# A change to a kernel

A Trainium2 kernel in raw Bass. Each change is traced through the code before it is run; then its result is given, and at the end why.

## The inputs

From the reference program:

~~~python
D_MODEL = 1024
BATCH = 1
SEQ = 1024
DEPTH = 1
MLA_HEADS = 8
QK_NOPE = 64
QK_ROPE = 32
V_HEAD = 64
Q_LORA = 256
KV_LORA = 128
ROPE_THETA = 10000.0
Q_BLOCK = 128
MLA_WIDTH = MLA_HEADS * V_HEAD
RWKV_HEADS = 8
RWKV_HEAD = 64
RWKV_WIDTH = RWKV_HEADS * RWKV_HEAD
DECAY_LORA = 64
A_LORA = 64
GATE_LORA = 128
GN_EPS = 64e-5
N_BRANCHES = 2
MIX_WIDTH = MLA_WIDTH + RWKV_WIDTH
FFN_HIDDEN = 2816
CONV_WIDTH = 3
NORM_EPS = 1e-6
MLA_COLS = Q_LORA + KV_LORA + QK_ROPE
RWKV_COLS = 3 * RWKV_WIDTH + A_LORA + 2 * DECAY_LORA + 2 * GATE_LORA
GATE_COLS = N_BRANCHES * D_MODEL
IN_COLS = MLA_COLS + RWKV_COLS + GATE_COLS
GLA_HEADS = 4
GLA_DK = 64
GLA_DV = 128
GLA_QK_WIDTH = GLA_HEADS * GLA_DK
GLA_WIDTH = GLA_HEADS * GLA_DV
GATE_RANK = 16
GATE_NORMALIZER = 16.0
CHUNK = 64
CONV_WIDTH_2 = D_MODEL // 2
CONV_GROUPS = 8
CONV_K = 3
MIX_WIDTH_2 = GLA_WIDTH + CONV_WIDTH_2
D_FF = int(math.ceil(8 * D_MODEL / 3 / 256) * 256)
COL_Q = GLA_QK_WIDTH
COL_K = GLA_QK_WIDTH
def setup_inputs(seed=0):
    out = dict(first_inputs(seed))
    for name, value in second_inputs(seed + 1).items():
        if name != "x":
            out[name + "_2"] = value
    return out
def setup_inputs(seed=0):
    import zlib
    import numpy as np
    out = dict(_drawn_inputs(seed))
    spreads = {}
    factors = {'q_a_norm_g': 8.0,
     'kv_a_norm_g': 8.0,
     'qn_norm_g': 8.0,
     'qr_norm_g': 8.0,
     'kn_norm_g': 8.0,
     'kr_norm_g': 8.0,
     'w2': 57.617,
     'ln_x_b': 14.53,
     'ffn_conv_b': 4.086,
     'b_gate_2': 8.0,
     'gla_norm_g_2': 24.45,
     'norm2_g_2': 5.06,
     'norm_f_g_2': 8.028,
     'a0': 6.959,
     'k_k': 5.621,
     'k_a': 5.123,
     'ln_x_g': 5.934,
     'norm_ffn_g': 2.739}
    for name, (base, spread) in spreads.items():
        noise = np.random.default_rng([zlib.crc32(name.encode()), seed]).standard_normal(out[name].shape)
        drawn = base * np.exp(spread * noise) if base else spread * noise
        out[name] = __import__('jax').numpy.asarray(drawn.astype(out[name].dtype))
    for name, factor in factors.items():
        out[name] = (out[name] * factor).astype(out[name].dtype)
    return out
~~~

## The kernel

This version passes the check below. Parts that the changes do not touch are left out, as marked.

~~~python
from contextlib import ExitStack
import math
import numpy as np
import concourse.bass as bass
from concourse import mybir
F32 = mybir.dt.float32
FR = mybir.dt.float32r
I32 = mybir.dt.int32
ACT = mybir.ActivationFunctionType
ALU = mybir.AluOpType
AX = mybir.AxisListType
P = 128
# ... lines 13 to 54 left out
        self.sems, self.value, self.frees, self.place, self.before, self.ends = {}, {}, {}, {}, {}, {}
# ... lines 56 to 65 left out
    def at(self, name, *key):
        if self.counting:
            return None, 1
        name, key = self.same.get((name, key), (name, key))
        return self.sems[name], self.value[name, key]
# ... lines 71 to 75 left out
    def dma(self, name, *key):
        return self.mark(name, key, 16)
# ... lines 78 to 98 left out
    def wait_ge(self, sem, value):
        if sem is not None and self.seen.get(id(sem), 0) < value:
            self.seen[id(sem)] = value
            self.e.wait_ge(sem, value)
    def sig(self, name, *key, frees=None):
        self.now = (name, key)
        if frees is not None and self.plan.counting:
            self.plan.frees.setdefault(frees, []).append(self.now)
        return self.plan.mark(name, key, 1)
# ... lines 108 to 162 left out
def v3(ap, k):
    return ap.rearrange("p (a b) -> p a b", a=k)
# ... lines 165 to 168 left out
def program(nc, a, out):
    ctx = ExitStack()
    with ctx:
        plan = Plan(nc, ctx)
        at, end, dma = plan.at, plan.end, plan.dma
        def region(st, name, n, dt=F32):
            return st.enter_context(nc.sbuf_tensor(name, [P, n], dt))[:, :]
        X, W, W1 = region(ctx, "X", 8192), region(ctx, "W", 4096), region(ctx, "W1", 2052)
        CS = region(ctx, "CS", len(CONST) * P + len(HALF) * 64 + 18)
        PC = region(ctx, "PC", sum(n for _, n in PCOLS))
        SM, OTB = region(ctx, "SM", 1024), region(ctx, "OTB", 512)
        room = ExitStack()
        HT, AR, EX = [region(room, n, w) for n, w in (("HT", 8192), ("AR", 22528), ("EX", 4096))]
# ... lines 182 to 195 left out
        ps = ctx.enter_context(nc.psum_tensor("ps", [P, 8, 512], F32))
        cst = {n: CS[:, i * P:(i + 1) * P] for i, n in enumerate(CONST)}
# ... lines 198 to 212 left out
        HT3, HH3, HL3 = v3(HT, 8), v3(HH, 8), v3(HL, 8)
# ... lines 214 to 222 left out
        GST = [W1[:, 512 * i:512 * i + 512] for i in range(4)]
        def take(pe, *key, n=1, banks=BANKS):
            b = plan.next_place(banks, key, n)[1]
            for tok in plan.releases(key):
                pe.wait_ge(*tok)
            return b
        def bank(*key):
            return plan.place.get(key, BANKS[0])[1]
# ... lines 231 to 242 left out
        def mm(pe, o, l, r, start, stop, lax=False):
            if lax:
                return pe.e.matmul(o, l, r, start=start, stop=stop, skip_group_check=True)
            return pe.e.matmul(o, l, r, start=start, stop=stop)
        def tr(pe, o, i):
            return pe.e.transpose(o, i, ident)
        def cp(e, o, x):
            return e.e.activation(o, x, ACT.Copy)
        def tt(e, o, x, y, op):
            return e.e.tensor_tensor(o, x, y, op)
        def ts(e, o, x, s1, s2, o1, o2):
            if s2 is None:
                return e.e.tensor_scalar(o, x, s1, None, o1)
            return e.e.tensor_scalar(o, x, s1, s2, o1, o2)
# ... lines 257 to 275 left out
        def norm1_pe(pe):
            pe.wait_ge(*at("dma_cst", "all"))
            for t in range(NT):
                for h in range(2):
                    b = take(pe, "norm1", t, h)
                    pe.wait_ge(*at("ve_norm1", "xs", t))
                    for j in range(4):
                        i = tr(pe, ps[:, b, j * P:(j + 1) * P], TN[t % 2][:, (4 * h + j) * P:(4 * h + j + 1) * P])
                    i.then_inc(*pe.sig("pe_norm1", t, h))
        def norm1_ve(ve):
            ve.wait_ge(*at("dma_cst", "all"))
            for t in range(NT):
                ss, xs = sm(t, 1), TN[t % 2]
                ve.wait_ge(*at("ae_norm1", "sq", t))
                ts(ve, ss, ss, 1.0 / D, EPS, ALU.mult, ALU.add).then_inc(*ve.sig("ve_norm1", "ms", t))
                ve.wait_ge(*at("ae_norm1", "rms", t))
                ve.e.reciprocal(ss, ss).then_inc(*ve.sig("ve_norm1", "rs", t))
                ve.wait_ge(*at("ve_norm1", "rs", t))
                ts(ve, xs, xt(t), ss, None, ALU.mult, None).then_inc(*ve.sig("ve_norm1", "xs", t))
# ... lines 295 to 353 left out
        def mla_pe(pe):
# ... lines 355 to 362 left out
            for t in range(NT):
                b = take(pe, "mct", t)
                pe.wait_ge(*at("ve_mla", "mcn", 2))
                for j in range(3):
                    x = tr(pe, ps[:, b, j * P:(j + 1) * P], MC3[:, t, j * P:(j + 1) * P])
# ... lines 368 to 380 left out
            for h in range(8):
                s = h % 2
                for n in range(2):
                    for g in range(2):
# ... lines 385 to 388 left out
                        for j in range(4):
                            t = 4 * g + j
                            x = tr(pe, ps[0:96, b, j * P:(j + 1) * P], K96[s][:, t, :] if n else Q4[:, t, h, :])
# ... lines 392 to 407 left out
        def mla_ve(ve):
# ... lines 409 to 411 left out
            for i, (lo, hi) in enumerate(MPARTS):
                red(ve, SSM[:, i, :], SQM3[:, :, lo:hi]).then_inc(*ve.sig("ve_mla", "ss", i))
            for i, (lo, hi) in enumerate(MPARTS):
                ve.wait_ge(*at("ve_mla", "ss", i))
                ts(ve, SSM[:, i, :], SSM[:, i, :], 1.0 / (hi - lo), EPS, ALU.mult,
                   ALU.add).then_inc(*ve.sig("ve_mla", "ms", i))
            ve.wait_ge(*at("ae_mla", "rms"))
            ve.e.reciprocal(sm(16, 24), sm(16, 24)).then_inc(*ve.sig("ve_mla", "rs"))
            ve.wait_ge(*at("ve_mla", "rs"))
            for i, (lo, hi) in enumerate(MPARTS):
                tt(ve, MC3[:, :, lo:hi], MC3[:, :, lo:hi], bl(SSM[:, i, :], hi - lo),
                   ALU.mult).then_inc(*ve.sig("ve_mla", "mcn", i))
            for t in range(NT):
# ... lines 425 to 428 left out
                ts(ve, CKT[:, t * P:(t + 1) * P], ps[:, b, 256:384], pc["g_kva"], None, ALU.mult,
# ... lines 430 to 445 left out
            for i, w in enumerate((64, 32, 64)):
                z = sm(64 + 64 * i, 64)
                ts(ve, z, z, 1.0 / w, EPS, ALU.mult, ALU.add).then_inc(*ve.sig("ve_mla", "hms", i))
# ... lines 449 to 466 left out
            for h in range(8):
                for n, dst in enumerate((HQT[h % 2], HKT[h % 2])):
# ... lines 469 to 474 left out
        def angles_ve(ve):
# ... lines 476 to 483 left out
            ts(ve, TMP, ANG, 1.0 / (2 * math.pi), magic, ALU.mult, ALU.add).then_inc(*ve.sig("ve_mla", "turns", 0))
            ve.wait_ge(*at("ve_mla", "turns", 0))
            ts(ve, TMP, TMP, -magic, None, ALU.add, None).then_inc(*ve.sig("ve_mla", "turns", 1))
            ve.wait_ge(*at("ve_mla", "turns", 1))
            for i, c in enumerate((c1, c2, 2 * math.pi - c1 - c2)):
                stt(ve, ANG, TMP, -c, ANG, ALU.mult, ALU.add).then_inc(*ve.sig("ve_mla", "ang", 1 + i))
                ve.wait_ge(*at("ve_mla", "ang", 1 + i))
            ts(ve, ANG, ANG, lim, -lim, ALU.min, ALU.max).then_inc(*ve.sig("ve_mla", "ang", "sin"))
# ... lines 492 to 494 left out
            ts(ve, TMP, TMP, -1.0, math.pi / 2, ALU.mult, ALU.add).then_inc(*ve.sig("ve_mla", "ang", "cos"))
        def mla_ae(ae):
            for t in range(NT):
                ae.wait_ge(*at("pe_mla", "mc", t))
                cp(ae, MC3[:, t, :], ps[:, bank("mc", t), 0:416]).then_inc(*ae.sig("ae_mla", "mc", t, frees=("mc", t)))
# ... lines 500 to 506 left out
            for t in range(NT):
                for hh in range(2):
                    ae.wait_ge(*at("pe_mla", "q", t, hh))
                    cp(ae, Q3[:, t, hh * 384:(hh + 1) * 384], ps[:, bank("q", t, hh), 0:384]).then_inc(
# ... lines 511 to 521 left out
            for h in range(8):
                for n, dst in enumerate((HQT[h % 2], HKT[h % 2])):
# ... lines 524 to 526 left out
                    cp(ae, dst[:, 512:1024], ps[0:96, bank("hT", h, n, 1), :]).then_inc(
# ... lines 528 to 543 left out
        def mla_sp(sp):
            gates_sp(sp, 0, 14)
            for h in range(8):
                for n, src in enumerate((HQT[h % 2], HKT[h % 2])):
# ... lines 548 to 565 left out
        def shift_pe(pe):
            mla_over(pe)
            for ft in range(16):
# ... lines 569 to 578 left out
                if 1 <= ft < 13:
                    for g in range(2):
                        b = take(pe, "uT", ft - 1, g)
                        pe.wait_ge(*at("ve_rw", "u", ft - 1))
                        for j in range(4):
                            x = tr(pe, ps[:, b, j * P:(j + 1) * P], U2[(ft - 1) % 2][:, (4 * g + j) * P:(4 * g + j + 1) * P])
                        x.then_inc(*pe.sig("pe_rw", "uT", ft - 1, g))
        def shift_ae(ae):
            mla_over(ae)
            for ft in range(16):
# ... lines 589 to 591 left out
                for h in range(2):
                    ae.wait_ge(*at("pe_rw", "proj", ft, h))
                    cp(ae, RAW[s][0:n, 1 + 512 * h:513 + 512 * h], ps[0:n, bank("rw", ft, h), :]).then_inc(
# ... lines 595 to 599 left out
                if 1 <= ft < 13:
                    for g in range(2):
                        ae.wait_ge(*at("pe_rw", "uT", ft - 1, g))
                        cp(ae, U3[:, 4 * g:4 * g + 4, (ft - 1) * P:ft * P], v3(ps[:, bank("uT", ft - 1, g), :], 4)).then_inc(
# ... lines 604 to 609 left out
        def shift_ve(ve):
# ... lines 611 to 613 left out
            ts(ve, C0, C0, -1.0, 1.0, ALU.mult, ALU.add).then_inc(*ve.sig("ve_rw", "c0"))
# ... lines 615 to 629 left out
        def shift_sp(sp):
            mla_over(sp)
            for i, (dst, src) in enumerate(((KKB, a["k_k"][0:1, :]), (KAB, a["k_a"][0:1, :]), (RKB, a["r_k"][0:1, :]),
# ... lines 633 to 639 left out
        rw_d, o_d, oa_d, g_d = a["rw_d"], a["o_d"], a["oa_d"], a["g_d"]
# ... lines 641 to 647 left out
        def prep_pe(pe):
            gates_pe(pe, 14, 16)
            pe.wait_ge(*at("dma_rows", "all"))
            for t in range(NT):
# ... lines 652 to 658 left out
                for d, sg in enumerate((sgf, sgb)):
# ... lines 660 to 677 left out
        def prep_ve(ve):
# ... lines 679 to 691 left out
            ts(ve, RN, RN, 1e-12, None, ALU.max, None).then_inc(*ve.sig("ve_rw", "rnmax"))
# ... lines 693 to 695 left out
            ts(ve, RN, RN, -1.0, None, ALU.mult, None).then_inc(*ve.sig("ve_rw", "rnneg"))
# ... lines 697 to 737 left out
            ve.close("prep", "ve")
        def prep_ge(ge):
            gates_ge(ge, 14, 16)
            for t in range(NT):
                aa, k2, kkn, bb, sgf, sgb, tm = WB[t % 2]
                ge.wait_ge(*at("ve_rw", "bb", t))
                ge.wait_ge(*at("ve_rw", "k2", t))
                ge.wait_ge(*at("ae_rw", "sig", t, "b"))
                for j, src in enumerate((U3[:, t, 0:512], k2, U3[:, t, 1024:1536], kkn, bb, sgf, sgb)):
                    x = ge.e.dma_start(rw_d[t, j], src)
                    if j < 6:
                        x.then_inc(*dma(f"dma_st{t % 2}", t, j))
                    else:
                        x.then_inc(*dma(f"dma_st{t % 2}", t))
                gates_ge(ge, 16 + 2 * t, 18 + 2 * t)
        def prep_sp(sp):
            gates_sp(sp, 14, 32)
        def prep_over(e):
            for g in ("pe", "ve", "ae"):
                e.wait_ge(*end("prep", g))
            e.wait_ge(*at("dma_st0", 6))
            e.wait_ge(*at("dma_st1", 7))
            for i in range(4):
                e.wait_ge(*at(f"dma_gst{i}", 28 + i))
        AQT = [HT[0:96, 2048 * i:2048 * i + 1024] for i in range(2)]
# ... lines 763 to 775 stand in the diff
                    yield
# ... lines 777 to 784 stand in the diff
        def att_sp(sp):
            def load(h):
                x = h % 2
# ... lines 788 to 801 stand in the diff
                    x = mm(pe, ps[:, b + j, :], AQT[h % 2][:, q * P:(q + 1) * P], AKT[h % 2][:, j * 512:(j + 1) * 512],
                           True, True)
                x.then_inc(*pe.sig("pe_att", "sc", i))
# ... lines 805 to 828 stand in the diff
                m, nb = sm(256 + i % 4, 1), sm(264 + i % 4, 1)
                b = bank("sc", i)
                ve.wait_ge(*at("pe_att", "sc", i))
# ... lines 832 to 858 stand in the diff
                ae.wait_ge(*at("ve_att", "nmax", i))
                if i >= 2:
                    ae.wait_ge(*at("pe_att", "pT", i - 2, 1))
                ae.e.activation(APB[i % 2], ps[:, b:b + 2, :].rearrange("p a b -> p (a b)"), ACT.Exp,
                                bias=sm(264 + i % 4, 1), scale=SCALE,
                                accum_out=sm(272 + i % 4, 1)).then_inc(*ae.sig("ae_att", "p", i, frees=("sc", i)))
# ... lines 865 to 882 stand in the diff
        ROWS = slice(0, 64), slice(64, 128)
        def scan_memory(d):
            left = [[r, 0] for r in ([AR[:, 0:14336], EX], [X, AR[:, 16384:22528], W])[d]]
            def part(n):
                for x in left:
                    if x[0].shape[1] - x[1] >= n:
                        x[1] += n
                        return x[0][:, x[1] - n:x[1]]
                raise RuntimeError("no room")
            def heads(n):
                return part(n).rearrange("p (h n) -> p h n", h=4)
            def pair(n):
                return part(512 if n == 2 else 256 * n).rearrange("p (a h n) -> p a h n", a=n, h=4)
            c = Scan()
            c.M4 = part(2048).rearrange("p (h c n) -> p h c n", h=4, c=4)
            c.ART = part(1024).rearrange("p (q c n) -> p q c n", q=4, c=2)
            c.BT, c.KT = v3(part(512), 4), v3(part(512), 4)
            c.E = [part(512) for _ in range(3)]
            c.Rt, c.Kt, c.Bt, c.At = c.E[0], c.E[1], part(512), part(512)
            c.r, c.k2, c.kkn, c.bb, c.sg = [part(512) for _ in range(5)]
            c.vb = [part(512) for _ in range(2)]
            c.An, c.G1, c.G2 = [heads(256) for _ in range(3)]
            c.D1, c.D2, c.D4 = [pair(2) for _ in range(3)]
            c.D8, c.XA, c.XB = [heads(256) for _ in range(3)]
# ... lines 907 to 913 stand in the diff
            c.dN, c.dT, c.g1, c.g2 = [cst[n] for n in (("DL", "DU", "G1L", "G2L") if d == 0 else ("DU", "DL", "G1U", "G2U"))]
            return c
        SC = [scan_memory(d) for d in range(2)]
        MU, VR = sm(620, 128), sm(748, 128)
        def tile_of(d, i):
            return i if d == 0 else 7 - i
        def hv(b, n=512):
            return v3(ps[:, b, 0:n], 4)
        def two(b):
            return ps[:, b, :].rearrange("p (a h n) -> p a h n", a=2, h=4)
        def by_parity(b):
            return ps[:, b:b + 2, 0:P].rearrange("p j (q n) -> p j q n", q=2)
        def even_odd(ap):
            return ap.rearrange("p (q j) n -> p j q n", j=2)
        STEPS = 13
        def scan_sp(sp, d):
            c = SC[d]
            def load(i):
                t = tile_of(d, i)
                for dst, j in ((c.sg, 5 + d), (c.r, 0), (c.k2, 1), (c.kkn, 3)):
                    sp.e.dma_start(dst, rw_d[t, j]).then_inc(*dma(f"dma_ld{d}", i, j))
                sp.e.dma_start(c.bb, rw_d[t, 4]).then_inc(*dma(f"dma_ld{d}", i))
                if i >= 2:
                    sp.wait_ge(*at(f"pe_s{d}", "S", i - 2, 1))
                sp.e.dma_start(c.vb[i % 2], rw_d[t, 2]).then_inc(*dma(f"dma_v{d}{i % 2}", i))
            for i in range(8):
# ... lines 940 to 952 left out
                sp.e.dma_start(o_d[d, tile_of(d, i)], c.OB).then_inc(*dma(f"dma_o{d}", i))
        def scan_pe(pe, d):
            c, PEs, VEs, AEs, GEs = SC[d], f"pe_s{d}", f"ve_s{d}", f"ae_s{d}", f"ge_s{d}"
            src, dst = ROWS[d], ROWS[1 - d]
            def diag(b, c0, lhs, rhs):
                for h in range(4):
                    for js in ROWS:
                        x = mm(pe, ps[js, b, c0 + 64 * h:c0 + 64 * h + 64], lhs[js, h, :], rhs[js, h, :], True, True)
                return x
            def kinds(i, u, q):
                p = 2 * u + q
                bs = [take(pe, PEs, "M", i, u, 2 * q + j) for j in range(2)]
                for c0, lhs in ((0, c.BT), (256, c.KT)):
                    for j, rows in enumerate(ROWS):
# ... lines 967 to 970 left out
            for i in range(8):
# ... lines 972 to 976 left out
                for n, x_ in enumerate((c.At, c.Rt, c.Bt, c.Kt)):
# ... lines 978 to 982 left out
                    for p in range(4):
                        x = tr(pe, ps[:, b, p * P:(p + 1) * P], x_[:, p * P:(p + 1) * P])
                    x.then_inc(*pe.sig(PEs, "T", i, n))
                yield
                for u in range(2):
                    b = take(pe, PEs, "An", i, u, n=2)
                    pe.wait_ge(*at(VEs, "T", i, 2))
                    for q in range(2):
                        p = 2 * u + q
                        for js in ROWS:
                            for n in range(2):
                                for j, rows in enumerate(ROWS):
# ... lines 995 to 1030 left out
                    for h in range(4):
                        for js in ROWS:
# ... lines 1033 to 1079 left out
                    for h in range(4):
                        for js in ROWS:
# ... lines 1082 to 1094 left out
                    for q in range(2):
                        z = slice(64 * q, 64 * q + 64)
                        for n in range(2):
                            for j, rows in enumerate(ROWS):
# ... lines 1099 to 1104 left out
        def state(pe, c, b, u, kind):
            for q in range(2):
                for j, rows in enumerate(ROWS):
                    mm(pe, ps[:, b + j, 64 * q:64 * q + 64], c.ART[rows, 2 * u + q, kind, :], c.SS[rows, 2 * u + q, :],
                       q == 0, False, lax=True)
        def rows_by(pe, b, h, lhs, rhs, last):
            for js in ROWS:
                x = mm(pe, ps[js, b + h % 2, 64 * (h // 2):64 * (h // 2) + 64], lhs[:, js], rhs, False, last, lax=True)
            return x
        def scan_ve(ve, d):
            c, PEs, VEs, AEs, GEs = SC[d], f"pe_s{d}", f"ve_s{d}", f"ae_s{d}", f"ge_s{d}"
            src, dst = ROWS[d], ROWS[1 - d]
# ... lines 1117 to 1124 left out
            for i in range(8):
# ... lines 1126 to 1141 left out
                for u in range(2):
                    b = bank(PEs, "An", i, u)
                    ve.wait_ge(*at(PEs, "An", i, u))
                    for n, mask in enumerate((c.dN, c.dT)):
# ... lines 1146 to 1182 left out
                    st, g = c.SS[:, 2 * u:2 * u + 2, :], G4[:, d, i, 2 * u:2 * u + 2]
# ... lines 1184 to 1189 left out
                o3 = v3(c.OB, 8)
# ... lines 1191 to 1193 left out
                ts(ve, mu, mu, 1.0 / 64, None, ALU.mult, None).then_inc(*ve.sig(VEs, "mu", i))
# ... lines 1195 to 1198 left out
        def scan_ae(ae, d):
            c, PEs, VEs, AEs, GEs = SC[d], f"pe_s{d}", f"ve_s{d}", f"ae_s{d}", f"ge_s{d}"
            src, dst = ROWS[d], ROWS[1 - d]
            def copy(o, x, nm, i, u):
                ae.wait_ge(*at(PEs, nm, i, u))
                cp(ae, o, x).then_inc(*ae.sig(AEs, nm, i, u, frees=(PEs, nm, i, u)))
            for i in range(8):
# ... lines 1206 to 1212 left out
                cp(ae, c.ART[:, :, 1, :], hv(bank(PEs, "T", i, 1))).then_inc(*ae.sig(AEs, "T", i, 1, frees=(PEs, "T", i, 1)))
                ae.wait_ge(*at(PEs, "T", i, 3))
                cp(ae, c.KT, hv(bank(PEs, "T", i, 3))).then_inc(*ae.sig(AEs, "T", i, 3, frees=(PEs, "T", i, 3)))
                yield
                for u in range(2):
# ... lines 1218 to 1242 left out
                    copy(even_odd(v3(c.OB[:, u * 256:(u + 1) * 256], 4)), by_parity(bank(PEs, "O", i, u)), "O", i, u)
                    yield
        def scan_ge(ge, d):
            c, PEs, VEs, AEs, GEs = SC[d], f"pe_s{d}", f"ve_s{d}", f"ae_s{d}", f"ge_s{d}"
            ge.e.memset(c.SS, 0.0).then_inc(*ge.sig(GEs, "S0"))
            for i in range(8):
# ... lines 1249 to 1263 left out
                ge.wait_ge(*at(VEs, "om", i))
                tt(ge, v3(c.E[2], 8), v3(c.OB, 8), v3(c.OB, 8), ALU.mult).then_inc(*ge.sig(GEs, "o2", i))
        LG, LB_ = W1[:, 0:512], W1[:, 512:1024]
        G2 = [W1[:, 1024:1536], W1[:, 1536:2048]]
        GT = [HT[:, 4096 + 512 * i:4608 + 512 * i] for i in range(4)]
        WO = [HT[:, 6144 + 512 * i:6656 + 512 * i] for i in range(4)]
        OAT3 = v3(HT[:, 0:4096], 4)
        OF = [X[:, 0:4096], X[:, 4096:8192]]
        VV = AR[:, 0:4096]
        SQT = AR[:, 6144:10240]
        OBT3 = v3(AR[:, 10240:14336], 4)
        GS = [UL[2], UL[3]]
        TY = [W1[:, 512 * i:512 * i + 512] for i in range(4)]
        def mix(k, n):
            o = AR[:, 16384 + 1024 * k:17408 + 1024 * k] if k < 6 else EX[:, 1024 * (k - 6):1024 * (k - 5)]
            return o[:, n]
        def half(h):
            return slice(512 * h, 512 * h + 512)
        def outa_sp(sp):
            def load(n):
                if n >= 4:
                    sp.wait_ge(*at("pe_mix", "a", 2 * (n - 4) + 1))
                sp.e.dma_start(WO[n % 4], a["w_o"][n][:, 0:512]).then_inc(*dma(f"dma_wo{n % 4}", n))
            def gate(i):
                if i >= 4:
                    sp.wait_ge(*at("ve_mix", "a", i - 4))
# ... lines 1290 to 1296 stand in the diff
            sp.e.dma_start(G2[0], a["g2"][0:128, :]).then_inc(*dma("dma_ln", 2))
            sp.e.dma_start(G2[1], a["g2"][128:256, :]).then_inc(*dma("dma_ln", "all"))
            for n in range(3):
                load(n)
            for i in range(3):
                gate(i)
            yield
            for n in range(8):
                if n + 3 < 8:
                    load(n + 3)
                for h in range(2):
                    if 2 * n + h + 3 < 16:
                        gate(2 * n + h + 3)
                    yield
        def outa_pe(pe):
            yield
            for n in range(8):
                w3 = v3(WO[n % 4], 4)
                for h in range(2):
                    b = take(pe, "outa", n, h)
                    pe.wait_ge(*at(f"dma_wo{n % 4}", n))
                    pe.wait_ge(*at("dma_oat", 0))
                    for k in range(4):
                        x = mm(pe, ps[:, b, :], w3[:, k, :], OAT3[:, k, half(h)], k == 0, k == 3)
                    x.then_inc(*pe.sig("pe_mix", "a", 2 * n + h))
# ... lines 1322 to 1360 left out
        def gn_pe(pe):
            for t in range(NT):
# ... lines 1363 to 1369 left out
                for p in range(4):
                    x = tr(pe, ps[:, b, p * P:(p + 1) * P], SQT[:, 512 + 512 * (t % 2) + p * P:640 + 512 * (t % 2) + p * P])
# ... lines 1372 to 1399 left out
        def var_ve(ve):
            ts(ve, VR, VR, 1.0 / 64, GN_EPS, ALU.mult, ALU.add).then_inc(*ve.sig("ve_mix", "var0"))
# ... lines 1402 to 1406 left out
        def gn_ae(ae):
            for t in range(NT):
                yield
                ae.wait_ge(*at("pe_mix", "gT", t))
                cp(ae, OBT3[:, :, t * P:(t + 1) * P], v3(ps[:, bank("gnT", t), :], 4)).then_inc(
# ... lines 1412 to 1424 left out
        def outb_sp(sp):
# ... lines 1426 to 1429 left out
            for h in range(2):
                for n in range(8):
                    if n >= 4:
                        sp.wait_ge(*at("ve_mix", "ty", h, n - 4))
                    elif h:
# ... lines 1435 to 1465 left out
        def outb_ae(ae):
            for h in range(2):
                for n in range(8):
                    ae.wait_ge(*at("ve_mix", "sum", h, n))
                    cp(ae, HL3[:, n, half(h)], mix(n, half(h))).then_inc(*ae.sig("ae_mix", "hi", h, n))
# ... lines 1471 to 1504 left out
            def take(self):
                if self.made == self.used:
                    self.one()
                self.used += 1
                return self.used - 1
# ... lines 1510 to 1516 left out
        def split_ae(ae):
            def one(i):
# ... lines 1519 to 1523 left out
                cp(ae, whi(i), wtile("split", i)[:, 0:todo[i][1]]).then_inc(*ae.sig("ae_split", i))
# ... lines 1525 to 1531 left out
        def split_pe(pe):
            return Split(skip)
        NTMP = [W1[:, 0:1024], W1[:, 1024:2048]]
        NTT = v3(OTB, 4)
        def norm_pe(pe, nm, banks):
            def half_(t, h):
                b = take(pe, nm, t, h, banks=banks)
                pe.wait_ge(*at("ve_" + nm, "xs", t))
                for j in range(4):
                    x = tr(pe, ps[:, b, j * P:(j + 1) * P], NTMP[t % 2][:, (4 * h + j) * P:(4 * h + j + 1) * P])
                x.then_inc(*pe.sig("pe_" + nm, t, h))
            return lambda bk: norm_steps(bk, skip, half_)
        def norm_ve(ve, nm, gain, over):
            def rows(t):
                ss = sm(t, 1)
                ve.wait_ge(*at("ae_" + nm, "sq", t))
                ts(ve, ss, ss, 1.0 / D, EPS, ALU.mult, ALU.add).then_inc(*ve.sig("ve_" + nm, "ms", t))
                ve.wait_ge(*at("ae_" + nm, "rms", t))
                ve.e.reciprocal(ss, ss).then_inc(*ve.sig("ve_" + nm, "rs", t))
                ve.wait_ge(*at("ve_" + nm, "rs", t))
                ts(ve, NTMP[t % 2], xt(t), ss, None, ALU.mult, None).then_inc(*ve.sig("ve_" + nm, "xs", t))
            def half_(t, h):
# ... lines 1554 to 1563 left out
            return lambda bk: norm_steps(bk, rows, half_)
        def norm_ae(ae, nm, row_ready, over):
# ... lines 1566 to 1575 left out
            def half_(t, h):
                ae.wait_ge(*at("ve_" + nm, "t", t, h))
                cp(ae, HH3[:, 4 * h:4 * h + 4, t * P:(t + 1) * P], NTT).then_inc(*ae.sig("ae_" + nm, "hi", t, h))
            return lambda bk: norm_steps(bk, rows, half_)
# ... lines 1580 to 1582 left out
        def feat_pe(pe, sp, nm, key, h_ready, ncol=P, step=8, banks=BANKS):
            i = sp.next()
            wh, wl = v3(whi(i), 8), v3(wlo(i), 8)
            for h in range(2):
# ... lines 1587 to 1590 left out
                for k in range(8):
# ... lines 1592 to 1596 left out
                    elif k == 7:
# ... lines 1598 to 1601 left out
        def tok_pe(pe, sp, bk, nm, nk, ncols, ah3, al3, a_ready, evac, from_norm=False):
            for tg in range(2):
                if from_norm:
                    bk.need(tg)
                for nh in range(ncols):
                    bs = [take(pe, nm, tg * 4 + j, nh, banks=MAIN) for j in range(4)]
                    for q in range(nk // 2):
# ... lines 1609 to 1612 left out
                        for kk in range(2):
                            k = 2 * q + kk
                            for j in range(4):
# ... lines 1616 to 1624 left out
                                elif k == nk - 1:
# ... lines 1626 to 1629 left out
        def tok_steps(sp, bk, nk, ncols, evac, from_norm=False):
# ... lines 1631 to 1656 left out
        RAWF = [W1[:, 0:1026], W1[:, 1026:2052]]
        def ffn_pe(pe, sp, bk, f_, h_ready, then):
# ... lines 1659 to 1661 left out
            for h in range(2):
                bk.need(h)
                for x, i in enumerate(ws):
# ... lines 1665 to 1669 left out
                    for k in range(8):
# ... lines 1671 to 1675 left out
                        elif k == 7:
# ... lines 1677 to 1681 left out
            for f in range(NF):
# ... lines 1683 to 1686 left out
                if f == 11:
                    down_pe(pe, sp, bk, nm, 0, 12, sa, skip)
# ... lines 1689 to 1692 left out
        def down_pe(pe, sp, bk, nm, f0, nf, sa, evac):
            for tg in range(2):
                for nh in range(2):
                    bs = [take(pe, nm + "d", f0, tg * 4 + j, nh, banks=MAIN) for j in range(4)]
                    for q in range(nf // 2):
# ... lines 1698 to 1701 left out
                        for kk in range(2):
# ... lines 1703 to 1705 left out
                            for j in range(4):
# ... lines 1707 to 1719 left out
                                elif k == nf - 1:
# ... lines 1721 to 1724 left out
        def down_steps(sp, bk, nf, part, evac):
            for tg in range(2):
                for nh in range(2):
                    for q in range(nf // 2):
                        sp.take()
                        for kk in range(2):
                            part(tg, nh, 2 * q + kk)
# ... lines 1732 to 1752 left out
        def ffn_ae(ae, sp, bk, f_, then, start_label):
# ... lines 1754 to 1759 left out
            for f in range(NF):
# ... lines 1761 to 1764 left out
                if conv:
                    for h in range(2):
# ... lines 1767 to 1769 left out
                        cp(ae, RAWF[s][:, 1 + 512 * h:513 + 512 * h], ps[:, bank(nm, f, 0, h), :]).then_inc(
# ... lines 1771 to 1780 left out
                if f == 11:
                    down_ae(ae, sp, bk, nm, ha, sa, 0, 12, skip)
# ... lines 1783 to 1786 left out
        def down_ae(ae, sp, bk, nm, ha, sa, f0, nf, evac):
            def part(tg, nh, k):
                kk = k % 2
                was = before_sa(f0, nf, tg, nh, k)
                ae.wait_ge(*at("ve_" + nm, "up", f0 + nf - 1, 1))
                if was:
                    ae.wait_ge(*at("pe_" + nm, "sa", *was))
                cp(ae, sa[:, kk * 1024:kk * 1024 + 512], ha[:, k, tg * 512:tg * 512 + 512]).then_inc(
                    *ae.sig("ae_" + nm, "sa", f0, tg, nh, k))
            down_steps(sp, bk, nf, part, evac)
        def ffn_ve(ve, sp, bk, f_, then, start_label):
# ... lines 1798 to 1803 left out
            if conv:
                for i, x in enumerate(RAWF):
# ... lines 1806 to 1808 left out
            for f in range(NF):
# ... lines 1810 to 1817 left out
                if conv:
                    ve.wait_ge(*at("ae_" + nm, "raw", f, 1))
                    ts(ve, dst, raw[:, 1:1025], pc["cw1"][:, f:f + 1], pc["cb"][:, f:f + 1], ALU.mult,
# ... lines 1821 to 1849 left out
        def down_ve(ve, sp, bk, nm, ha, sa, f0, nf, ready):
            def part(tg, nh, k):
                kk = k % 2
                ah, al = sa[:, kk * 1024:kk * 1024 + 512], sa[:, kk * 1024 + 512:kk * 1024 + 1024]
                ve.wait_ge(*at("ae_" + nm, "sa", f0, tg, nh, k))
                tt(ve, al, ha[:, k, tg * 512:tg * 512 + 512], ah.bitcast(F32), ALU.subtract).then_inc(
                    *ve.sig("ve_" + nm, "sa", f0, tg, nh, k))
# ... lines 1857 to 1862 left out
            down_steps(sp, bk, nf, part, evac)
# ... lines 1864 to 1876 left out
        UC, CC = W1[:, 0:1026], W1[:, 1026:2050]
# ... lines 1878 to 1890 left out
        def proj2_ae(ae, sp, bk):
            def evac(t, nh):
# ... lines 1893 to 1895 left out
                if nh < 2:
                    cp(ae, (QK3, V23)[nh][:, t, :], ps[:, bank("tok2", t, nh), :]).then_inc(
# ... lines 1898 to 1969 left out
        def conv_ae(ae, sp):
            def after(j, n):
                if n == 0:
                    for h in range(2):
# ... lines 1974 to 1976 left out
                        cp(ae, CC[:, half(h)], ps[:, bank("cv", j, 0, h), :]).then_inc(
                            *ae.sig("ae_cv", j, h, frees=("cv", j, 0, h)))
            return conv_steps(sp, after)
        def conv_ve(ve, sp):
# ... lines 1981 to 1984 left out
            def after(j, n):
                dst = OC3[:, j, :]
                if n == 1:
# ... lines 1988 to 1997 left out
                    ts(ve, dst, UC[:, 2:1026], pc["gw2"][:, j:j + 1], None, ALU.mult, None).then_inc(*ve.sig("ve_cv", "c2", j))
# ... lines 1999 to 2009 left out
        def gla_pe(pe):
            for t in range(NT):
# ... lines 2012 to 2024 left out
                for q in range(2):
                    tr(pe, ps[:, b, q * P:(q + 1) * P], qi[:, q * P:(q + 1) * P])
                for q in range(2):
                    x = tr(pe, ps[:, b, (2 + q) * P:(3 + q) * P], ki[:, q * P:(q + 1) * P])
# ... lines 2029 to 2045 left out
                for c in range(2):
                    if c:
                        pe.wait_ge(*at("ve_gla", "SG", t, 0, 1))
                    elif t:
# ... lines 2050 to 2066 left out
        def gla_ae(ae):
            x_over(ae)
            for t in range(NT):
# ... lines 2070 to 2085 left out
                cp(ae, QKT, ps[:, bank("gT", t), :]).then_inc(*ae.sig("ae_gla", "T", t, frees=("gT", t)))
# ... lines 2087 to 2094 left out
                cp(ae, og, ps[:, bank("gO", t), :]).then_inc(*ae.sig("ae_gla", "O", t, frees=("gO", t)))
# ... lines 2096 to 2101 left out
        def gla_ve(ve):
            x_over(ve)
            ve.e.memset(SG, 0.0).then_inc(*ve.sig("ve_gla", "SG0"))
            for t in range(NT):
# ... lines 2106 to 2129 left out
                for c in range(2):
# ... lines 2131 to 2133 left out
                    elif t:
# ... lines 2135 to 2150 left out
                og, rs = QK3[:, t, :], RS2[:, 4 * t:4 * t + 4]
                ve.wait_ge(*at("ae_gla", "sq", t))
                red(ve, rs, ST3).then_inc(*ve.sig("ve_gla", "ss", t))
                ve.wait_ge(*at("ve_gla", "ss", t))
                ts(ve, rs, rs, 1.0 / 128, EPS, ALU.mult, ALU.add).then_inc(*ve.sig("ve_gla", "ms", t))
                ve.wait_ge(*at("ae_gla", "rms", t))
                ve.e.reciprocal(rs, rs).then_inc(*ve.sig("ve_gla", "rs", t))
                ve.wait_ge(*at("ve_gla", "rs", t))
                tt(ve, v3(og, 4), v3(og, 4), bl(rs, 128), ALU.mult).then_inc(*ve.sig("ve_gla", "on", t))
# ... lines 2160 to 2166 left out
        def cat_pe(pe):
            for t in range(NT):
                b = take(pe, "ogT", t)
                pe.wait_ge(*at("ve_gla", "og", t))
                for p in range(4):
                    x = tr(pe, ps[:, b, p * P:(p + 1) * P], QK3[:, t, p * P:(p + 1) * P])
                x.then_inc(*pe.sig("pe_cat", t))
        def cat_ae(ae):
            gla_over(ae)
            for h in range(2):
                for t in range(4 * h, 4 * h + 4):
                    ae.wait_ge(*at("pe_cat", t))
                    cp(ae, HH3[:, 0:4, t * P:(t + 1) * P], v3(ps[:, bank("ogT", t), :], 4)).then_inc(*ae.sig("ae_cat", t))
                cp(ae, HH3[:, 4:8, half(h)], OC3[:, :, half(h)]).then_inc(*ae.sig("ae_cat", "c", h))
# ... lines 2181 to 2195 left out
        NFB = W1[:, 1024:2048]
# ... lines 2197 to 2204 left out
        def last_ae(ae):
            def rows(t, x):
                if x == 0:
# ... lines 2208 to 2212 left out
                    ae.e.activation(W1[:, 0:1024], xt(t), ACT.Square, accum_out=ss).then_inc(*ae.sig("ae_last", "sq", t))
# ... lines 2214 to 2216 left out
        def last_ve(ve):
            def rows(t, x):
                ss = sm(940 + t, 1)
                if x == 0:
                    ve.wait_ge(*at("ae_last", "sq", t))
                    ts(ve, ss, ss, 1.0 / D, EPS, ALU.mult, ALU.add).then_inc(*ve.sig("ve_last", "ms", t))
                    ve.wait_ge(*at("ae_last", "rms", t))
                    ve.e.reciprocal(ss, ss).then_inc(*ve.sig("ve_last", "rs", t))
                else:
                    ve.wait_ge(*at("ve_last", "rs", t))
# ... lines 2227 to 2239 left out
        def tensor_program(pe):
# ... lines 2241 to 2265 left out
            ffn_pe(pe, sp, bk, "2", lambda h: normed("n2", h), skip)
# ... lines 2267 to 2380 left out
def kernel(**inputs):
# ... lines 2382 to 2427 left out
    a["oa_d"] = nc.dram_tensor("oa_d", [512, 1024], F32, kind="Internal").ap()
# ... lines 2429 to 2431 left out
    a["g_d"] = nc.dram_tensor("g_d", [16, 2, P, 512], F32, kind="Internal").ap()
    a["rw_d"] = nc.dram_tensor("rw_d", [8, 7, P, 512], F32, kind="Internal").ap()
    a["o_d"] = nc.dram_tensor("o_d", [2, 8, P, 512], F32, kind="Internal").ap()
# ... lines 2435 to 2438 left out
~~~

## The check

Each version is built for the chip and then run in the instruction-level simulator with its race detector on. The run must end, and the outputs must be finite and agree with the reference within bounds. A version can fail by a data race, a semaphore race, a deadlock, NaN or inf, wrong values, a read of memory that it has not written, or a refusal by the build. The simulator fills memory that was never written with NaN and refuses most reads of bytes that still belong to an earlier tile.

## Change 1, to the kernel above

~~~diff
--- before.py
+++ after.py
@@ -763,13 +763,16 @@
         AKT = [HT[0:96, 2048 * i + 1024:2048 * i + 2048] for i in range(2)]
         AVH = [v3(HT[:, 4096 + 512 * i:4608 + 512 * i], 8) for i in range(2)]
         APB = [HT[:, 5120 + 1024 * i:6144 + 1024 * i] for i in range(2)]
-        AOP, AOP3 = HT[:, 7168:8192], v3(HT[:, 7168:8192], 8)
-        APT = [W1[:, 1024 * i:1024 * (i + 1)] for i in range(2)]
+        AOT = [OTB, HT[:, 7168:7680]]
+        def apt(i):
+            return (W1[:, 0:1024], W1[:, 1024:2048], SC[0].spare, SC[1].spare)[i % 4]
+        def head_tile(i):
+            return i // 8, i % 8 // 2 + 4 * (i % 2)
         def att_steps(scores, transp, pv, load):
             load(0)
             yield
             for i in range(66):
-                if i % 8 == 2 and i // 8 + 1 < 8:
+                if i % 8 == 4 and i // 8 + 1 < 8:
                     load(i // 8 + 1)
                 if i < 64:
                     scores(i)
@@ -777,8 +780,8 @@
                 if 1 <= i <= 64:
                     transp(i - 1)
                     yield
-                if i >= 2:
-                    pv(i - 2)
+                if i % 2 and i >= 3:
+                    pv((i - 3) // 2)
                     yield
         def skip(*_):
             pass
@@ -788,14 +791,14 @@
                 if h == 0:
                     prep_over(sp)
                 if h >= 2:
-                    sp.wait_ge(*at("pe_att", "pv", 8 * (h - 2) + 7))
+                    sp.wait_ge(*at("pe_att", "pv", 4 * (h - 2) + 3))
                 sp.e.dma_start(AQT[x], a["qk_d"][h, 0]).then_inc(*dma(f"dma_head{x}", h, "q"))
                 sp.e.dma_start(AKT[x], a["qk_d"][h, 1]).then_inc(*dma(f"dma_head{x}", h, "k"))
                 sp.e.dma_start(AVH[x], a["v_d"][h].rearrange("p (t n) -> p t n", t=8)).then_inc(*dma(f"dma_head{x}", h))
             return att_steps(skip, skip, skip, load)
         def att_pe(pe):
             def scores(i):
-                h, q = divmod(i, 8)
+                h, q = head_tile(i)
                 b = take(pe, "sc", i, n=2)
                 pe.wait_ge(*at(f"dma_head{h % 2}", h))
                 for j in range(2):
@@ -805,24 +808,18 @@
             def transp(i):
                 for g in range(2):
                     b = take(pe, "pT", i, g)
-                    pe.wait_ge(*at("ae_att", "p", i))
+                    pe.wait_ge(*at("ve_att", "p", i))
                     for j in range(4):
                         x = tr(pe, ps[:, b, j * P:(j + 1) * P], APB[i % 2][:, (4 * g + j) * P:(4 * g + j + 1) * P])
                     x.then_inc(*pe.sig("pe_att", "pT", i, g))
-            def pv(i):
-                h, q = divmod(i, 8)
-                b = take(pe, "pv", i)
-                pe.wait_ge(*at("ae_att", "pT", i, 1))
+            def pv(m):
+                h = m // 4
+                b = take(pe, "pv", m)
+                pe.wait_ge(*at("ae_att", "pT", 2 * m + 1, 1))
                 for j in range(8):
-                    x = mm(pe, ps[:, b, 0:64], APT[i % 2][:, j * P:(j + 1) * P], AVH[h % 2][:, j, :], j == 0, j == 7)
-                x.then_inc(*pe.sig("pe_att", "pv", i))
-                if i % 16 == 15:
-                    for g in range(2):
-                        b = take(pe, "oT", i, g)
-                        pe.wait_ge(*at("ve_att", "o", i))
-                        for j in range(4):
-                            x = tr(pe, ps[:, b, j * P:(j + 1) * P], AOP[:, (4 * g + j) * P:(4 * g + j + 1) * P])
-                        x.then_inc(*pe.sig("pe_att", "oT", i, g))
+                    for y, cols_ in enumerate(ROWS):
+                        x = mm(pe, ps[cols_, b, 0:P], AVH[h % 2][:, j, :], apt(2 * m + y)[:, j * P:(j + 1) * P], j == 0, j == 7)
+                x.then_inc(*pe.sig("pe_att", "pv", m))
             return att_steps(scores, transp, pv, skip)
         def att_ve(ve):
             def scores(i):
@@ -832,27 +829,13 @@
                 red(ve, m, ps[:, b:b + 2, :].rearrange("p a b -> p (a b)"), ALU.max).then_inc(*ve.sig("ve_att", "max", i))
                 ve.wait_ge(*at("ve_att", "max", i))
                 ts(ve, nb, m, -SCALE, None, ALU.mult, None).then_inc(*ve.sig("ve_att", "nmax", i))
-            def pv(i):
-                h, q = divmod(i, 8)
+            def transp(i):
                 rs = sm(272 + i % 4, 1)
                 ve.wait_ge(*at("ae_att", "p", i))
                 ve.e.reciprocal(rs, rs).then_inc(*ve.sig("ve_att", "inv", i))
                 ve.wait_ge(*at("ve_att", "inv", i))
-                ve.wait_ge(*at("pe_att", "pv", i))
-                if i >= 16:
-                    ve.wait_ge(*at("pe_att", "oT", 16 * (i // 16) - 1, 1))
-                ts(ve, AOP3[:, q, (h % 2) * 64:(h % 2) * 64 + 64], ps[:, bank("pv", i), 0:64], rs, None, ALU.mult,
-                   None).then_inc(*ve.sig("ve_att", "o", i, frees=("pv", i)))
-                if i % 16 == 15:
-                    for g in range(2):
-                        ve.wait_ge(*at("pe_att", "oT", i, g))
-                        if g:
-                            ve.wait_ge(*at("dma_oa", i, 0))
-                        elif i > 16:
-                            ve.wait_ge(*at("dma_oa", i - 16, 1))
-                        ve.e.tensor_copy(OTB, ps[:, bank("oT", i, g), :]).then_inc(
-                            *ve.sig("ve_att", "oT", i, g, frees=("oT", i, g)))
-            return att_steps(scores, skip, pv, skip)
+                ts(ve, APB[i % 2], APB[i % 2], rs, None, ALU.mult, None).then_inc(*ve.sig("ve_att", "p", i))
+            return att_steps(scores, transp, skip, skip)
         def att_ae(ae):
             def scores(i):
                 b = bank("sc", i)
@@ -865,18 +848,26 @@
             def transp(i):
                 for g in range(2):
                     ae.wait_ge(*at("pe_att", "pT", i, g))
-                    if i >= 2:
-                        ae.wait_ge(*at("pe_att", "pv", i - 2))
-                    cp(ae, APT[i % 2][:, 512 * g:512 * g + 512], ps[:, bank("pT", i, g), :]).then_inc(
+                    if i >= 4:
+                        ae.wait_ge(*at("pe_att", "pv", i // 2 - 2))
+                    cp(ae, apt(i)[:, 512 * g:512 * g + 512], ps[:, bank("pT", i, g), :]).then_inc(
                         *ae.sig("ae_att", "pT", i, g, frees=("pT", i, g)))
-            return att_steps(scores, transp, skip, skip)
+            def pv(m):
+                h, q = divmod(m, 4)
+                ae.wait_ge(*at("pe_att", "pv", m))
+                if h >= 2:
+                    ae.wait_ge(*at(f"dma_oa{h % 2}", h - 2, 1))
+                cp(ae, AOT[h % 2][:, q * P:(q + 1) * P], ps[:, bank("pv", m), 0:P]).then_inc(
+                    *ae.sig("ae_att", "o", m, frees=("pv", m)))
+            return att_steps(scores, transp, pv, skip)
         def att_ge(ge):
-            def pv(i):
-                if i % 16 == 15:
-                    pr = i // 16
-                    for g in range(2):
-                        ge.wait_ge(*at("ve_att", "oT", i, g))
-                        ge.e.dma_start(oa_d[pr * P:(pr + 1) * P, 512 * g:512 * g + 512], OTB).then_inc(*dma("dma_oa", i, g))
+            def pv(m):
+                if m % 4 == 3:
+                    h = m // 4
+                    ge.wait_ge(*at("ae_att", "o", m))
+                    for g, half_ in enumerate(ROWS):
+                        ge.e.dma_start(oa_d[64 * h:64 * h + 64, 512 * g:512 * g + 512], AOT[h % 2][half_, :]).then_inc(
+                            *dma(f"dma_oa{h % 2}", h, g))
             return att_steps(skip, skip, pv, skip)
         class Scan:
             pass
@@ -907,7 +898,7 @@
             c.X1, c.X2 = pair(3), pair(2)
             c.H2, c.T, c.V2 = [heads(256) for _ in range(3)]
             c.TT, c.Y, c.U = heads(512), heads(256), heads(256)
-            c.SS, c.OB = v3(part(256), 4), part(512)
+            c.SS, c.OB, c.spare = v3(part(256), 4), part(512), part(1024)
             c.TC = cst["TCF"] if d == 0 else cst["TCB"]
             first = CONST.index("SU" if d == 0 else "SL") * P
             c.mask2 = CS[:, first:first + 256]
@@ -1290,7 +1281,8 @@
                 sp.e.dma_start(GT[i % 4], g_d[i // 2, i % 2]).then_inc(*dma(f"dma_gt{i % 4}", "a", i))
             for g in ("pe", "ve", "ae"):
                 sp.wait_ge(*end("att", g))
-            sp.wait_ge(*at("dma_oa", 63, 1))
+            sp.wait_ge(*at("dma_oa0", 6, 1))
+            sp.wait_ge(*at("dma_oa1", 7, 1))
             sp.e.dma_start(OAT3, oa_d.rearrange("(k p) n -> p k n", p=P)).then_inc(*dma("dma_oat", 0))
             sp.e.dma_start(LG, row(a["ln_x_g"])).then_inc(*dma("dma_ln", 0))
             sp.e.dma_start(LB_, row(a["ln_x_b"])).then_inc(*dma("dma_ln", 1))
~~~

### Trace

1. The diff, hunk by hunk.
 - Hunk 763: `AOP` goes; `AOT = [OTB, HT[:, 7168:7680]]`, four `apt` slots (two in W1, two in `spare`) and `head_tile` arrive; loads move to `i % 8 == 4`; `pv` runs on odd i with index m = (i-3)//2.
 - `att_sp`: the load waits on `pv` 4(h-2)+3.
 - `att_pe`: transposes wait on `ve_att p`; `pv` accumulates two tiles into the two partition halves of one bank; the `oT` transposes go.
 - `att_ve`: `pv` goes; a new `transp` scales `APB` in place.
 - `att_ae`: new slot waits; new `pv` copies into `AOT`.
 - `att_ge`: two half-partition DMAs per head, on `dma_oa0`/`dma_oa1`.
 - `scan_memory`: `c.spare`, 1024 columns.
 - `outa_sp`: waits on both new semaphores.

2. Does `spare` fit? First fit, d=0, in AR (14336) then EX (4096): M4 2048, ART 3072, BT/KT 4096, E 5632, Bt/At 6656, five tiles 9216, vb 10240, An..G2 11008, D1..D4 12544, D8..XB 13312, X1 14080. X2 (512) goes to EX; H2 fills AR to 14336. T and V2 bring EX to 1024, TT 1536, Y/U 2048, SS 2304, OB 2816, spare 3840, below 4096. For d=1: X fills at 8192 after kkn; bb and sg 1024, vb 2048, An..G2 2816, D's 4352, D8..XB 5120, X1 5888 in the AR piece; X2 goes to W, H2 fills 6144; W then follows the same counts to 3840 of 4096. No "no room" error. The slices are `EX[2816:3840]` and `W[2816:3840]`, private to attention even if the scan runs alongside.

3. Can an older user still hold those slices, OTB or HT 7168:7680? `att_sp` runs `prep_over` before head 0, waiting for the PE, VE and AE ends of prep, `dma_st` and `dma_gst`. Every attention write follows: scores wait `dma_head`, `max` waits `pe_att sc`, exp waits `nmax`, and the `apt` and `AOT` copies come later still. `APB` ends at HT column 7168, so `AOT[1]` is clear of it. `SC` and `ROWS` are defined below `apt` but read only when the engine functions run. Closed by `prep_over(sp)`.

4. `apt` recycling. i=4 reuses slot 0, last read by pv(0); the wait is `4//2-2` = 0. i=5 waits 0, i=6 and i=7 wait pv(1), i=63 waits pv(29), whose operands were 58 and 59, and 59%4 = 63%4 = 3. PE issues pv(0) in trip 3, pv(1) in trip 5; AE needs them in trips 5 and 7. pv(m) waits `pT` 2m+1, made by AE in trip 2m+2, while PE issues pv(m) in trip 2m+3. Last: trip 65 gives pv(31), waiting pT 63 from trip 64. Complete and acyclic.

5. In-place `APB` scaling. VE waits `ae_att p` i, takes the reciprocal, waits `inv`, then `ts(ve, APB[i % 2], APB[i % 2], rs, ...)` signals `p`; PE transposes only after that. Does exp(i+2) overwrite early? It waits `pT` i, behind the scaling. `accum_out` slot 272+i%4 returns at i+4; exp(i+4) waits pT(i+2), behind `ve_att p` i+2, behind the scaling of i. The bias slot 264+i%4 is rewritten after VE has waited `ae_att p` i+2. Source and destination coincide exactly, so the partial-overlap hazard does not arise.

6. Pairing and layout. `head_tile(2m)` gives q = m%4, `head_tile(2m+1)` gives 4+m%4. For m=5: i=10 is head 1 tile 1, i=11 head 1 tile 5; `h = m // 4` is 1. The product of V [128 keys, 64] and apt [128 keys, 128 queries] is [64, 128], already transposed. The lower half covers tokens 0–511, the upper 512–1023. The DMA writes rows 64h to 64h+64, columns 512g on: the arrangement the removed transposes made. The normalization has moved ahead of PV along each query's row, which is algebraically equal.

7. Two open groups in one bank: does the second `j == 0` start clear the first? The outputs are partitions 0–63 and 64–127. The Trainium skill's PSUM page states that a start clears the bank over only the quadrants written and that groups in different quadrants are independent; different column tiles may also write one bank together. The operands start at partition 0 with 64 weight columns, and the output starts at 0 or 64, a legal column tile; `rows_by` already writes `ps[js, ...]` at K=128. Both groups start and stop properly, so skipping the group check is not obviously needed. How open groups are tracked is not printed; this stays a residual doubt, not a finding. The signal sits on the last matmul, and the TensorE page states that matmuls complete in program order, so AE sees both halves.

8. Banks. `sc` is freed by exp, `pT` by AE's copy, `pv` by `ae.sig("ae_att", "o", m, frees=("pv", m))`. Could VE's earlier wait on `ae_att p` close a circle? VE issues scores(i) before transp(i-1); exp(i-1) needs nmax(i-1) and pT(i-3), both from earlier trips. No cycle appears. The removed `oT` users leave no printed waiter.

9. Loads. load(1) is issued in trip 4 and used in trip 8. load(2), trip 12, waits pv(3), PE trip 9; that pv follows all head-0 scores, so Q, K and V are all free. load(7) at trip 52 waits pv 23, PE trip 49.

10. Output DMAs. Head 0 takes `dma_oa0` to 16 and 32; AE waits 32 before m=8, so both DMAs have landed. Head 2's DMAs wait `ae_att o` 11, behind that wait, so no later increment can stand in. GE issues head 0 in trip 9 and AE needs it in trip 19. Heads 6 and 7 carry the final values, which `outa_sp` awaits before reading `oa_d` and before `WO[2]` reuses HT 7168:7680. W1, EX and W reuse follows the `att` ends, whose closing lines are left out.

11. Forecast: no certain fault was met. The riskiest access is the interleaved pair of accumulations in one bank, closed by `ps[cols_, b, 0:P]` falling in disjoint quadrants; next is the four-slot reuse, closed by `pv", i // 2 - 2`. The remaining risk is a group check or an unseen user of the memory. The version should pass.

Verdict before the run: it passes the check (chance of passing: 80 in 100).

### Result

The version passed the check. It also gave the right result on a Trainium2 chip.

## Why change 1 passed

A near version failed with a semaphore race:

~~~text
SemaphoreRace: Activation (I-25908) waits for semaphore $174 dma_oa >= 32, which can be met by Pool (I-28819) (incremented it to 16), Pool (I-28820) (incremented it to 32) and also by Pool (I-28851) (incremented it to 48), Pool (I-28852) (incremented it to 64): on hardware the wait may pass after either.
~~~

From that version to this one:

~~~diff
--- before.py
+++ after.py
@@ -857,5 +857,5 @@
                 ae.wait_ge(*at("pe_att", "pv", m))
                 if h >= 2:
-                    ae.wait_ge(*at("dma_oa", h - 2, 1))
+                    ae.wait_ge(*at(f"dma_oa{h % 2}", h - 2, 1))
                 cp(ae, AOT[h % 2][:, q * P:(q + 1) * P], ps[:, bank("pv", m), 0:P]).then_inc(
                     *ae.sig("ae_att", "o", m, frees=("pv", m)))
@@ -868,5 +868,5 @@
                     for g, half_ in enumerate(ROWS):
                         ge.e.dma_start(oa_d[64 * h:64 * h + 64, 512 * g:512 * g + 512], AOT[h % 2][half_, :]).then_inc(
-                            *dma("dma_oa", h, g))
+                            *dma(f"dma_oa{h % 2}", h, g))
             return att_steps(skip, skip, pv, skip)
         class Scan:
@@ -1282,5 +1282,6 @@
             for g in ("pe", "ve", "ae"):
                 sp.wait_ge(*end("att", g))
-            sp.wait_ge(*at("dma_oa", 7, 1))
+            sp.wait_ge(*at("dma_oa0", 6, 1))
+            sp.wait_ge(*at("dma_oa1", 7, 1))
             sp.e.dma_start(OAT3, oa_d.rearrange("(k p) n -> p k n", p=P)).then_inc(*dma("dma_oat", 0))
             sp.e.dma_start(LG, row(a["ln_x_g"])).then_inc(*dma("dma_ln", 0))
~~~

The easiest place to break was the reuse of `AOT[h % 2]`. Activation's copies for head 2 (m = 8 to 11) overwrite `AOT[0]`, which head 0's two DMAs read. The guard is `ae.wait_ge(*at(f"dma_oa{h % 2}", h - 2, 1))`, with GE incrementing the semaphore of the same parity.

In the near version all heads shared `dma_oa`. Head 0 raised it to 16 and 32, head 1 to 48 and 64. GE issues head 1's DMAs once `ae_att o` 7 is done, and nothing orders their completion after Activation's wait at m = 8 or after head 0's increments. The message says this: I-25908 waits for 32, which I-28819 and I-28820 (likely head 0) or I-28851 and I-28852 (likely head 1) can meet.

The deciding rule is in the message and in the Trainium skill's DMA page: DMAs in flight together on one semaphore can fill each other's count.

With parity semaphores, head 2's increments follow `ae_att o` 11, which Activation signals after its wait for 32. Only head 0's two DMAs can meet that wait, and 32 is their full sum. The last hunk waits for each parity's final value before `oa_d` is read. Harm from the near version on a chip: not run.

The trace in hindsight. The forecast was right. Step 10 decided it: 16 and 32 on `dma_oa0`, the wait before m = 8 in trip 19, and head 2's DMAs behind `ae_att o` 11. The recount agrees: `spare` is columns 2816 to 3840 in EX and W, pv(29) read slot 59%4 = 3, and load(7) waits for pv 23 of trip 49. The pass settles step 7's doubt about the group check for these two half-bank groups, and the chip's right result agrees with the quadrant rule there. Steps 3 and 10 leaned on left-out lines for earlier users of the buffers and for the `att` ends; no failure appeared there.

To carry over. When a change lets output DMAs of two alternating buffers be in flight together, check that each increment on the semaphore which a buffer's reuse wait does not count is ordered after the wait or after the increments it counts.
